# A change to a kernel

A Trainium2 kernel in Tile for eight cores. Each change is traced through the code before it is run; then its result is given, and at the end why.

## The inputs

From the reference program:

~~~python
D_MODEL = 2048
BATCH = 1
SEQ = 512
DEPTH = 1
RW_HEADS = 16
RW_HEAD = 64
RW_DIM = RW_HEADS * RW_HEAD
DECAY_LORA = 96
ICLR_LORA = 96
GATE_LORA = 256
GN_EPS = 64e-5
ATT_HEADS = 16
ATT_KV_HEADS = 4
ATT_GROUP = ATT_HEADS // ATT_KV_HEADS
ATT_HEAD = 64
ATT_Q_DIM = ATT_HEADS * ATT_HEAD
ATT_KV_DIM = ATT_KV_HEADS * ATT_HEAD
WINDOW = 128
BLOCK = 128
D_FF = 5632
CONV_W = 3
RMS_EPS = 1e-6
NEG_BIG = -1e30
RW_SHIFT_COLS = 3 * RW_DIM + DECAY_LORA + ICLR_LORA + GATE_LORA
ATT_COLS = ATT_Q_DIM + 2 * ATT_KV_DIM
GATE_COLS = 2 * D_MODEL
IN_COLS = RW_SHIFT_COLS + ATT_COLS + GATE_COLS
kernel_name = "hybrid_rwkv7_swa_gated_convffn"
_drawn_inputs = setup_float32
def setup_float32(seed: int = 0) -> dict:
    key = jax.random.key(0)
    ks = jax.random.split(key, 26)
    f32 = jnp.float32
    L = DEPTH
    nrm = lambda k, shape, s: jax.random.normal(k, shape, f32) * s
    return {
        "x": nrm(ks[0], (BATCH, SEQ, D_MODEL), 1.0),
        "norm1_g": 1.0 + nrm(ks[1], (L, D_MODEL), 0.02),
        "w_in": nrm(ks[2], (L, D_MODEL, IN_COLS), D_MODEL ** -0.5),
        "rw_mu": jax.random.uniform(ks[3], (L, RW_SHIFT_COLS), f32),
        "rw_w0": jax.random.uniform(ks[4], (L, RW_DIM), f32, -6.0, -1.0),
        "rw_w2": nrm(ks[5], (L, DECAY_LORA, RW_DIM), 0.1 * DECAY_LORA ** -0.5),
        "rw_a0": nrm(ks[6], (L, RW_DIM), 0.5),
        "rw_a2": nrm(ks[7], (L, ICLR_LORA, RW_DIM), ICLR_LORA ** -0.5),
        "rw_g2": nrm(ks[8], (L, GATE_LORA, RW_DIM), GATE_LORA ** -0.5),
        "rw_k_k": 0.85 + nrm(ks[9], (L, RW_DIM), 0.02),
        "rw_k_a": 1.0 + nrm(ks[10], (L, RW_DIM), 0.02),
        "rw_r_k": nrm(ks[11], (L, RW_HEADS, RW_HEAD), 0.1),
        "rw_gn_w": 1.0 + nrm(ks[12], (L, RW_DIM), 0.02),
        "rw_gn_b": nrm(ks[13], (L, RW_DIM), 0.02),
        "q_norm_g": 1.0 + nrm(ks[14], (L, ATT_HEAD), 0.02),
        "k_norm_g": 1.0 + nrm(ks[15], (L, ATT_HEAD), 0.02),
        "attn_sinks": nrm(ks[16], (L, ATT_HEADS), 0.5),
        "w_branch": nrm(ks[17], (L, RW_DIM + ATT_Q_DIM, D_MODEL), RW_DIM ** -0.5),
        "w_out": nrm(ks[18], (L, D_MODEL, D_MODEL), D_MODEL ** -0.5),
        "norm2_g": 1.0 + nrm(ks[19], (L, D_MODEL), 0.02),
        "w_up": nrm(ks[20], (L, D_MODEL, 2 * D_FF), D_MODEL ** -0.5),
        "conv_w": nrm(ks[21], (L, CONV_W, 2 * D_FF), CONV_W ** -0.5),
        "conv_b": nrm(ks[22], (L, 2 * D_FF), 0.02),
        "w_down": nrm(ks[23], (L, D_FF, D_MODEL), D_FF ** -0.5),
    }
def setup_float32(seed=0):
    import zlib
    import numpy as np
    out = dict(_drawn_inputs(seed))
    spreads = {}
    factors = {'norm1_g': 4.031,
     'rw_w2': 64.0,
     'rw_k_k': 200.0,
     'rw_k_a': 8.0,
     'rw_gn_w': 200.0,
     'rw_gn_b': 200.0,
     'q_norm_g': 200.0,
     'k_norm_g': 200.0,
     'attn_sinks': 31.4,
     'norm2_g': 32.272,
     'conv_b': 32.296}
    for name, (base, spread) in spreads.items():
        noise = np.random.default_rng([zlib.crc32(name.encode()), seed]).standard_normal(out[name].shape)
        drawn = base * np.exp(spread * noise) if base else spread * noise
        out[name] = __import__('jax').numpy.asarray(drawn.astype(out[name].dtype))
    for name, factor in factors.items():
        out[name] = (out[name] * factor).astype(out[name].dtype)
    return out
def setup_inputs():
    return {k: jnp.asarray(v).astype(jnp.bfloat16) for k, v in setup_float32(0).items()}
~~~

## The kernel

This version passes the check below.

~~~python
import math
import numpy as np
import ml_dtypes
import concourse.bass as bass
from concourse import mybir
BF = mybir.dt.bfloat16
F32 = mybir.dt.float32
ALU = mybir.AluOpType
ACT = mybir.ActivationFunctionType
AX = mybir.AxisListType
G8 = [list(range(8))]
CORES = ("core_a", "core_b", "hbm")
NEG = -1e30
T = 512
HT = 256
LN_C = -0.5 * math.exp(-0.5)
def input_shard_spec():
    last2 = (None, CORES)
    last3 = (None, None, CORES)
    mid3 = (None, CORES, None)
    return {
        "w_branch": last3, "w_out": last3, "w_down": last3,
        "rw_w0": last2, "rw_a0": last2, "rw_k_k": last2, "rw_k_a": last2,
        "rw_gn_w": last2, "rw_gn_b": last2, "rw_r_k": mid3,
        "rw_w2": last3, "rw_a2": last3, "rw_g2": last3,
        "attn_sinks": last2, "norm2_g": last2,
    }
def _consts():
    p = np.arange(128)
    same = (p[:, None] // 64) == (p[None, :] // 64)
    eye = np.eye(128)
    strict_t = (same & (p[:, None] < p[None, :])).astype(float)
    incl_t = (same & (p[:, None] <= p[None, :])).astype(float)
    strict = strict_t.T
    blk = same.astype(float)
    t64 = lambda m: m[:, 0:64] + m[:, 64:128]
    cb = np.concatenate(
        [eye, t64(strict_t), t64(incl_t), t64(strict_t), t64(incl_t), t64(strict), t64(eye), blk, eye - blk / 64.0,
         np.ones((128, 128)), blk[:, [0, 64]]],
        axis=1,
    ).astype(ml_dtypes.bfloat16)
    d = (128 + p[:, None] - np.arange(256)[None, :]).astype(np.float32)
    ok = (d >= 0) & (d < 128)
    slopes = np.exp2(-8.0 * np.arange(1, 17, dtype=np.float32) / 16).astype(np.float32)
    al = np.where(ok[None], -slopes[:, None, None] * d[None], np.float32(NEG)).astype(np.float32)
    al = al.reshape(8, 2, 128, 256).transpose(0, 2, 1, 3).reshape(8 * 128, 512).copy()
    return cb, al, eye.astype(np.float32)
def kernel(tc, ins, outs):
    nc = tc.nc
    V, S, P, TE, SY = nc.vector, nc.scalar, nc.gpsimd, nc.tensor, nc.sync
    pid = SY.partition_id()
    kvh = pid // 2
    cb_np, al_np, eye_np = _consts()
    cb_d = nc.inline_tensor(cb_np, name="constbf")
    al_d = nc.inline_tensor(al_np, name="alibi")
    ey_d = nc.inline_tensor(eye_np, name="eyef")
    win = ins["w_in"][0].rearrange("(k p) c -> p k c", p=128)
    wup = ins["w_up"][0].rearrange("(k p) c -> p k c", p=128)
    with (
        tc.sbuf_pool(name="keep", bufs=1) as kp,
        tc.psum_pool(name="mm", bufs=2) as pmm,
        tc.psum_pool(name="rw", bufs=4) as prw,
        tc.psum_pool(name="at", bufs=2) as pat,
        tc.manual_schedule(engines={mybir.EngineType.SP}),
    ):
        bp_cm = tc.sbuf_pool(name="big", bufs=1)
        bp = bp_cm.__enter__()
        def big(shape, dt, name, kb):
            return bp.tile(list(shape), dt, name=name, tag=name, offset=int(kb * 1024))
        def mmt(shape=(128, 512), dt=F32):
            return pmm.tile(list(shape), dt, tag="mm", name="mmps")
        def rwt(shape=(128, 512), dt=F32):
            return prw.tile(list(shape), dt, tag="rw", name="rwps")
        def att_t(shape=(128, 512), dt=F32):
            return pat.tile(list(shape), dt, tag="at", name="atps")
        cb = kp.tile([128, 898], BF, name="cb")
        ident_t = kp.tile([128, 128], BF, name="ident")
        ident = ident_t[:]
        mask4 = cb[:, 128:384].rearrange("p (a t) -> p a t", t=64)
        masklow, eyec, blk, center, ones, hsel = (
            cb[:, 384:448], cb[:, 448:512], cb[:, 512:640], cb[:, 640:768], cb[:, 768:896], cb[:, 896:898])
        eyef = kp.tile([128, 128], F32, name="eyef")
        vg = kp.tile([16, 128], BF, name="vg")
        va = kp.tile([16, 128], BF, name="va")
        vm = kp.tile([4, 128], BF, name="vm")
        V.memset(vm[:], 0.0)
        xs = big([128, 4, 2048], BF, "xs", 48)
        xr = ins["x"][0].rearrange("(t p) d -> p t d", p=128)
        w_l = big([128, 16, 56], BF, "w_l", 88)
        w_r = big([128, 16, 128], BF, "w_r", 94)
        w_k = big([128, 16, 128], BF, "w_k", 90)
        w_v = big([128, 16, 128], BF, "w_v", 98)
        w_q = big([128, 16, 128], BF, "w_q", 80)
        w_kv = big([128, 16, 128], BF, "w_kv", 84)
        lw2 = kp.tile([56, 2, 128], BF, name="lw2")
        la2 = kp.tile([56, 3, 128], BF, name="la2")
        lg2 = kp.tile([56, 5, 128], BF, name="lg2")
        V.memset(la2[:], 0.0)
        V.memset(lg2[:], 0.0)
        w2, a2, g2 = ins["rw_w2"][0], ins["rw_a2"][0], ins["rw_g2"][0]
        alb = kp.tile([128, 2, 256], F32, name="alb")
        snk = kp.tile([128, 2], BF, name="snk")
        xo = kp.tile([128, 4, 256], BF, name="xo")
        vb = kp.tile([44, 128], BF, name="vb")
        w_b = big([128, 16, 256], BF, "w_b", 24)
        w_o = big([128, 16, 256], BF, "w_o", 32)
        w_u0 = big([128, 8, 2, 704], BF, "w_u0", 114)
        tiny = [lambda o=o, i=i: SY.dma_start(out=o, in_=i) for o, i in [
            (lw2[:, 0, :], w2[0:56, :]), (lw2[0:40, 1, :], w2[56:96, :]),
            (va[0:1, :], ins["rw_w0"][:, :]), (va[1:2, :], ins["rw_a0"][:, :]),
            (va[2:3, :], ins["rw_k_k"][:, :]), (va[3:4, :], ins["rw_k_a"][:, :]),
            (la2[40:56, 0, :], a2[0:16, :]), (la2[:, 1, :], a2[16:72, :]), (la2[0:24, 2, :], a2[72:96, :]),
            (va[4:5, :], ins["rw_gn_w"][:, :]), (va[5:6, :], ins["rw_gn_b"][:, :]),
            (va[6:7, :], ins["rw_r_k"].rearrange("a h d -> a (h d)")),
            (va[7:9, :], ins["norm2_g"][0].rearrange("(k p) -> k p", p=128)),
            (va[9:10, 0:64], ins["q_norm_g"][:, :]), (va[9:10, 64:128], ins["q_norm_g"][:, :]),
            (va[10:11, 0:64], ins["k_norm_g"][:, :]), (va[10:11, 64:128], ins["k_norm_g"][:, :]),
            (lg2[24:56, 0, :], g2[0:32, :]), (lg2[:, 1:5, :], g2[32:256, :].rearrange("(j p) c -> p j c", p=56)),
        ]]
        def some(n):
            for _ in range(n):
                tiny.pop(0)()
        SY.dma_start(out=ident, in_=cb_d[:, 0:128])
        SY.dma_start(out=vg[:], in_=ins["norm1_g"][0].rearrange("(k p) -> k p", p=128))
        for c in range(2):
            for t in range(2):
                SY.dma_start(out=xs[:, t, c * 1024:c * 1024 + 1024], in_=xr[:, t, c * 1024:c * 1024 + 1024])
        SY.dma_start(out=vm[0:3, :],
                     in_=ins["rw_mu"][0, 0:3072].rearrange("(j c) -> j c", c=1024)[:, bass.ds(pid * 128, 128)])
        SY.dma_start(out=vm[3:4, 0:56], in_=ins["rw_mu"][:, bass.ds(pid * 56 + 3072, 56)])
        SY.dma_start(out=w_l[:], in_=win[:, :, bass.ds(pid * 56 + 3072, 56)])
        SY.dma_start(out=eyef[:], in_=ey_d[:, :])
        SY.dma_start(out=w_k[:], in_=win[:, :, bass.ds(pid * 128 + 1024, 128)])
        some(2)
        SY.dma_start(out=w_r[:], in_=win[:, :, bass.ds(pid * 128, 128)])
        some(2)
        SY.dma_start(out=w_v[:], in_=win[:, :, bass.ds(pid * 128 + 2048, 128)])
        some(2)
        SY.dma_start(out=cb[:, 128:], in_=cb_d[:, 128:])
        SY.dma_start(out=xs[:, 2, :], in_=xr[:, 2, :])
        some(2)
        SY.dma_start(out=xs[:, 3, :], in_=xr[:, 3, :])
        some(5)
        SY.dma_start(out=w_q[:], in_=win[:, :, bass.ds(pid * 128 + 3520, 128)])
        some(3)
        SY.dma_start(out=w_kv[:, :, 0:64], in_=win[:, :, bass.ds(kvh * 64 + 4544, 64)])
        some(3)
        SY.dma_start(out=w_kv[:, :, 64:128], in_=win[:, :, bass.ds(kvh * 64 + 4800, 64)])
        SY.dma_start(out=alb[:].rearrange("p a b -> p (a b)"), in_=al_d[bass.ds(pid * 128, 128), :])
        SY.dma_start(out=snk[:], in_=ins["attn_sinks"][0:1, :].broadcast_to([128, 2]))
        SY.dma_start(out=xo[:], in_=xr[:, :, bass.ds(pid * 256, 256)])
        cw, cbi = ins["conv_w"][0], ins["conv_b"][0]
        bulk = []
        def load(out, in_):
            d = SY.dma_start(out=out, in_=in_)
            if len(bulk) >= 3:
                tc.add_manual_dep(d.ins, bulk[-3].ins.name,
                                  mybir.DependencyInfo(mybir.DependencyClass.Sync, mybir.DependencyReason.DATA))
            bulk.append(d)
        def late_loads():
            for w, n in ((w_b, "w_branch"), (w_o, "w_out")):
                for q in range(2):
                    load(w[:, 8 * q:8 * q + 8, :], ins[n][0].rearrange("(k p) c -> p k c", p=128)[:, 8 * q:8 * q + 8, :])
            for q in range(4):
                for g in range(2):
                    load(w_u0[:, 2 * q:2 * q + 2, g, :], wup[:, 2 * q:2 * q + 2, bass.ds(pid * 704 + g * 5632, 704)])
            for j in range(3):
                for g in range(2):
                    SY.dma_start(out=vb[j * 10 + g * 5:j * 10 + g * 5 + 5, :],
                                 in_=cw[j, bass.ds(pid * 704 + g * 5632, 640)].rearrange("(m c) -> m c", c=128))
                    SY.dma_start(out=vb[40 + j:41 + j, g * 64:g * 64 + 64],
                                 in_=cw[j:j + 1, bass.ds(pid * 704 + g * 5632 + 640, 64)])
            for g in range(2):
                SY.dma_start(out=vb[30 + g * 5:35 + g * 5, :],
                             in_=cbi[bass.ds(pid * 704 + g * 5632, 640)].rearrange("(m c) -> m c", c=128))
                SY.dma_start(out=vb[43:44, g * 64:g * 64 + 64],
                             in_=ins["conv_b"][:, bass.ds(pid * 704 + g * 5632 + 640, 64)])
        vcol = kp.tile([128, 32], F32, name="vcol")
        vgp = att_t((128, 16), BF)
        TE.transpose(vgp[:], vg[:], ident[0:16, 0:16])
        V.tensor_copy(vcol[:, 0:16], vgp[:])
        g1 = lambda k: vcol[:, k:k + 1]
        rmask = kp.tile([128, HT], F32, name="rmask")
        P.memset(rmask[:], 1.0)
        P.memset(rmask[:].rearrange("p (c t) -> p c t", t=64)[:, :, 0:1], 0.0)
        hT = big([128, 16, T], BF, "hT", 64)
        rstd = kp.tile([128, T], F32, name="rstd")
        ssq = kp.tile([128, 4], F32, name="ssq")
        junk = big([128, 2048], BF, "junk", 106)
        mhalf = kp.tile([128, 8], F32, name="mhalf")
        V.memset(mhalf[:], -0.5)
        half = kp.tile([128, 1], F32, name="half")
        V.memset(half[:], 0.5)
        lnc = kp.tile([128, 1], F32, name="lnc")
        V.memset(lnc[:], LN_C)
        def rsq_bcast(src, n, scale, add, name, alloc=rwt):
            s = kp.tile([128, 8], F32, name="rsq", tag="rsq" + name, bufs=1)
            sv = s[:, 0:2 * n]
            V.tensor_scalar(sv, src, scale, add, op0=ALU.mult, op1=ALU.add)
            P.tensor_tensor(sv, sv, mhalf[:, 0:2 * n], op=ALU.pow)
            X = kp.tile([128, (n + 1) // 2, 2, 128], F32, name="rsx", tag="rsx" + name[0], bufs=1)
            w = 128 // min(n, 2)
            for i in range(0, n, 2):
                c = min(n, 2)
                V.tensor_copy(X[:, i // 2].rearrange("p j (d t) -> p j d t", t=w),
                              sv.rearrange("p (j n) -> p j n", n=n)[:, :, i:i + c].unsqueeze(3).to_broadcast([128, 2, c, w]))
            outp = []
            for i in range(0, n, 2):
                ps = alloc((128, 2, 128))
                for j in range(2):
                    TE.transpose(ps[:, j, :], X[:, i // 2, j, :], eyef[:])
                outp.append(ps[:].rearrange("p j t -> p (j t)"))
            return outp
        def xprep(h):
            for k4 in range(4):
                ps = att_t((128, 4, HT), BF)
                for kk in range(4):
                    for j in range(2):
                        TE.transpose(ps[:, kk, j * 128:(j + 1) * 128],
                                     xs[:, 2 * h + j, (4 * k4 + kk) * 128:(4 * k4 + kk + 1) * 128], ident)
                d = hT[:, 4 * k4:4 * k4 + 4, h * HT:(h + 1) * HT]
                if k4 % 2 == 0:
                    V.tensor_tensor(d, ps[:], vcol[:, 4 * k4:4 * k4 + 4].unsqueeze(2).to_broadcast([128, 4, HT]), op=ALU.mult)
                else:
                    for kk in range(4):
                        k = 4 * k4 + kk
                        S.activation(d[:, kk, :], ps[:, kk, :], ACT.Copy, scale=g1(k))
            for j in range(2):
                t = 2 * h + j
                S.activation(junk[:], xs[:, t, :], ACT.Square, accum_out=ssq[:, t:t + 1])
            (ps,) = rsq_bcast(ssq[:, 2 * h:2 * h + 2], 1, 1.0 / 2048, 1e-6, "x", att_t)
            S.copy(rstd[:, h * HT:(h + 1) * HT], ps)
        xprep(0)
        mu_r, mu_k, mu_v, _, w0, a0, k_k, k_a, gn_w, gn_b, r_k = [vcol[:, 16 + i:17 + i] for i in range(11)]
        mu_l = vcol[0:56, 19:20]
        n2g = lambda a: vcol[:, 27 + a:28 + a]
        kgain = vcol[:, 30:31]
        vx = kp.tile([128, 12], F32, name="vx")
        om_r, om_k, om_v, om_l = vx[:, 0:1], vx[:, 1:2], vx[:, 2:3], vx[0:56, 3:4]
        w0h, a0h, omka, qgain = vx[:, 4:5], vx[:, 5:6], vx[:, 6:7], vx[:, 7:8]
        vps = att_t((128, 4), BF)
        TE.transpose(vps[:], vm[:], ident[0:4, 0:4])
        V.tensor_copy(vcol[:, 16:20], vps[:])
        V.tensor_scalar(vx[:, 0:4], vcol[:, 16:20], -1.0, 1.0, op0=ALU.mult, op1=ALU.add)
        def vectors():
            vps = att_t((128, 11), BF)
            TE.transpose(vps[:], va[0:11, :], ident[0:11, 0:11])
            V.tensor_copy(vcol[:, 20:31], vps[:])
            V.tensor_scalar(vx[:, 4:6], vcol[:, 20:22], 0.5, None, op0=ALU.mult)
            V.tensor_scalar(vx[:, 6:7], k_a, -1.0, 1.0, op0=ALU.mult, op1=ALU.add)
            V.tensor_scalar(vx[:, 7:8], vcol[:, 29:30], 0.125, None, op0=ALU.mult)
        def zmm(w, h, m=128, off=0):
            ps = mmt((128, HT))
            for k in range(16):
                TE.matmul(ps[0:m, :], w[:, k, off:off + m], hT[:, k, h * HT:(h + 1) * HT], start=k == 0, stop=k == 15)
            return ps
        zlast = kp.tile([128, 5], F32, name="zlast")
        V.memset(zlast[:], 0.0)
        hs = lambda h: slice(h * HT, (h + 1) * HT)
        zshift = {n: [kp.tile([128, HT], F32 if n == "k" else BF, name=f"zs_{n}{h}") for h in range(2)] for n in "rkvl"}
        def zrw(n, w, h, mu, om, m=128):
            ps = zmm(w, h, m)
            z = kp.tile([128, 1 + HT], F32, name="zb", tag="zb", bufs=2)
            i = "rkvl".index(n)
            V.tensor_copy(z[0:m, 0:1], zlast[0:m, i if h else 4:(i if h else 4) + 1])
            V.tensor_tensor(z[0:m, 1:1 + HT], ps[0:m, :], rstd[0:m, hs(h)], op=ALU.mult)
            t = kp.tile([128, HT], F32, name="zt", tag="zt", bufs=2)
            S.activation(t[0:m, :], z[0:m, 1:1 + HT], ACT.Copy, scale=om)
            V.scalar_tensor_tensor(zshift[n][h][0:m, :], z[0:m, 0:HT], mu, t[0:m, :], op0=ALU.mult, op1=ALU.add)
            if not h:
                V.tensor_copy(zlast[0:m, i:i + 1], z[0:m, HT:HT + 1])
            return zshift[n][h]
        def gather(out, src, pat, stream):
            with tc.collective(replica_groups=G8, shared_outs=[out], sems=1, stream=stream) as cc:
                (recv,) = cc.sems
                inc = cc.remote_dma_broadcast_einops(out, src, remote_sem=recv, repeat=pat)
                cc.wait_inc(recv, inc, acquire=[out])
        lall = [big([56, 8, HT], BF, f"lall{h}", 4 * h) for h in range(2)]
        zr, zk, zv = {}, {}, {}
        def zstage(h):
            if h:
                xprep(h)
            zl = zrw("l", w_l, h, mu_l, om_l, 56)
            gather(lall[h][:], zl[0:56, :], "R p f -> S p R f", "l")
            zk[h] = zrw("k", w_k, h, mu_k, om_k)
            zr[h] = zrw("r", w_r, h, mu_r, om_r)
            zv[h] = zrw("v", w_v, h, mu_v, om_v)
        zstage(0)
        vectors()
        rp_cm = tc.sbuf_pool(name="rwkv", bufs=1)
        rp = rp_cm.__enter__()
        pb = kp.tile([128, 8, 65], F32, name="pb")
        V.memset(pb[:, :, 0:1], 1.0)
        MQ = kp.tile([128, 8, 2, 128], BF, name="MQ")
        P.memset(MQ[:], 0.0)
        Hs = [None] + [kp.tile([128, 128], BF, name=f"H{c}", tag="H", bufs=3) for c in range(1, 9)]
        omine = [kp.tile([128, 2, HT], BF, name=f"omine{h}") for h in range(2)]
        orw = [big([128, 8, HT], BF, f"orw{h}", 4 * h) for h in range(2)]
        oat = [big([128, 8, HT], BF, f"oat{h}", 8 + 4 * h) for h in range(2)]
        def rf(name, dt=F32, shape=(128, HT), bufs=1):
            return rp.tile(list(shape), dt, name=name, tag=name, bufs=bufs)
        def c4(ap):
            return ap.rearrange("p (c t) -> p c t", t=64)
        gcol = kp.tile([128, 1], F32, name="gcol")
        gcp = rwt((128, 1))
        for i in range(5):
            TE.matmul(gcp[:], lg2[:, i, :], ones[0:56, 0:1], start=i == 0, stop=i == 4)
        V.tensor_scalar(gcol[:], gcp[:], 0.5, None, op0=ALU.mult)
        def rwkv(h):
            la = lall[h]
            th = rf("th", BF, (56, 2, HT))
            S.activation(th[:], la[:, 0:2, :], ACT.Tanh)
            sg = big([56, 5, HT], BF, f"sg{h}", 44)
            S.activation(sg[:], la[:, 3:8, :], ACT.Tanh, scale=0.5)
            wa = rwt((128, 2, HT))
            TE.matmul(wa[:, 0, :], lw2[:, 0, :], th[:, 0, :], start=True, stop=False)
            TE.matmul(wa[:, 0, :], lw2[0:40, 1, :], th[0:40, 1, :], start=False, stop=True)
            TE.matmul(wa[:, 1, :], la2[:, 0, :], la[:, 1, :], start=True, stop=False)
            TE.matmul(wa[:, 1, :], la2[:, 1, :], la[:, 2, :], start=False, stop=False)
            TE.matmul(wa[:, 1, :], la2[0:24, 2, :], la[0:24, 3, :], start=False, stop=True)
            tw = rf("kb")
            S.activation(tw[:], wa[:, 0, :], ACT.Tanh, scale=0.5, bias=w0h)
            ta = rf("rn")
            S.activation(ta[:], wa[:, 1, :], ACT.Tanh, scale=0.5, bias=a0h)
            lw = rf("lw")
            S.activation(lw[:], tw[:], ACT.Identity, scale=LN_C, bias=lnc[:, 0:1])
            a = rf("a")
            S.activation(a[:], ta[:], ACT.Identity, scale=0.5, bias=half[:, 0:1])
            L = rf("L")
            V.tensor_tensor_scan(L[:], rmask[:], lw[:], 0.0, op0=ALU.mult, op1=ALU.add)
            pbh = pb[:, 4 * h:4 * h + 4, :]
            S.activation(pbh[:, :, 1:65], c4(L[:]), ACT.Exp)
            eN = rf("eN")
            S.activation(eN[:], L[:], ACT.Exp, scale=-1.0)
            Pc, Pp, Pt = pbh[:, :, 64:65], pbh[:, :, 0:64], pbh[:, :, 1:65]
            k, r, v = zk[h], zr[h], zv[h]
            sq = rf("sq", BF)
            S.activation(sq[:], k[:], ACT.Square, scale=k_k)
            ss = rwt((128, 2, 2))
            for j in range(2):
                TE.matmul(ss[:, j, :], sq[:, j * 128:(j + 1) * 128], hsel, start=True, stop=True)
            sm4 = rf("sm4", F32, (128, 4))
            V.tensor_scalar(sm4[:], ss[:].rearrange("p j d -> p (j d)"), 1e-24, None, op0=ALU.max)
            (rn,) = rsq_bcast(sm4[:], 2, 1.0, 0.0, "k")
            kkn = rf("kkn")
            V.scalar_tensor_tensor(kkn[:], k[:], k_k, rn, op0=ALU.mult, op1=ALU.mult)
            AR = big([128, 2, HT], BF, f"AR{h}", 46.5)
            V.scalar_tensor_tensor(c4(AR[:, 0, :]), c4(kkn[:]), -1.0, Pp, op0=ALU.mult, op1=ALU.mult)
            V.tensor_tensor(c4(AR[:, 1, :]), c4(r[:]), Pt, op=ALU.mult)
            kb = rf("kb")
            V.tensor_tensor(kb[:], kkn[:], a[:], op=ALU.mult)
            BK = big([128, 2, HT], F32, f"BK{h}", 108)
            V.tensor_tensor(BK[:, 0, :], kb[:], eN[:], op=ALU.mult)
            af = rf("lw")
            V.tensor_scalar(af[:], a[:], k_a, omka, op0=ALU.mult, op1=ALU.add)
            kp_ = rf("L")
            V.tensor_tensor(kp_[:], k[:], af[:], op=ALU.mult)
            V.tensor_tensor(BK[:, 1, :], kp_[:], eN[:], op=ALU.mult)
            BKb = big([128, 2, HT], BF, f"BKb{h}", 140)
            S.copy(BKb[:], BK[:])
            TMc = rf("TMc", BF, (128, 2, HT))
            for i in range(2):
                V.tensor_tensor(c4(TMc[:, i, :]), c4(BK[:, i, :]), Pc.to_broadcast([128, 4, 64]), op=ALU.mult)
            rk = rf("rk", BF)
            V.scalar_tensor_tensor(rk[:], r[:], r_k, kp_[:], op0=ALU.mult, op1=ALU.mult)
            bps = rwt((128, HT))
            TE.matmul(bps[:], blk, rk[:], start=True, stop=True)
            bon = rf("bon")
            V.tensor_tensor(bon[:], bps[:], v[:], op=ALU.mult)
            V.tensor_scalar(bon[:], bon[:], gn_b, None, op0=ALU.add)
            gps = rwt((128, HT))
            for i in range(5):
                m = slice(0, 56)
                TE.matmul(gps[:], lg2[m, i, :], sg[m, i, :], start=i == 0, stop=i == 4)
            gt = rf("gt", BF)
            S.activation(gt[:], gps[:], ACT.Identity, scale=0.5, bias=gcol[:])
            tmp = rwt((128, 2, 4, 128), BF)
            for j in range(2):
                TE.transpose(tmp[:, j, 0, :], AR[:, 0, j * 128:(j + 1) * 128], ident)
                for i in range(3):
                    src = TMc[:, i, :] if i < 2 else v[:]
                    TE.transpose(tmp[:, j, 1 + i, :], src[:, j * 128:(j + 1) * 128], ident)
            TM = big([128, 2, 4, 128], BF, f"TM{h}", 106)
            S.copy(TM[:], tmp[:])
            units = [(2 * j + hd, j, hd, c) for j in range(2) for hd in range(2) for c in range(2)]
            sl = lambda i: slice(i * 64, i * 64 + 64)
            tok = lambda j, c: slice(j * 128 + c * 64, j * 128 + c * 64 + 64)
            AT = big([128, 4, 4, 64], BF, f"AT{h}", 136)
            N = [rf("N", BF, (128, 4, 64), bufs=2)] + [None] * 5
            Nt = [None] * 5
            for hd in range(2):
                ps = rwt((128, 2, 4, 64))
                nps = rwt((128, 2, 64))
                for u, j, hh, c in units:
                    if hh != hd:
                        continue
                    ts = tok(j, c)
                    ar = AR[sl(hd), :, ts]
                    TE.matmul(ps[sl(c), j, 0:2, :], BKb[sl(hd), 0, ts], ar, start=True, stop=True)
                    TE.matmul(ps[sl(c), j, 2:4, :], BKb[sl(hd), 1, ts], ar, start=True, stop=True)
                    TE.matmul(nps[sl(c), j, :], AR[sl(hd), 0, ts], BKb[sl(hd), 0, ts], start=True, stop=True)
                V.tensor_tensor(AT[:, hd::2, :, :], ps[:], mask4.unsqueeze(1).to_broadcast([128, 2, 4, 64]), op=ALU.mult)
                V.tensor_tensor(N[0][:, hd::2, :], nps[:], masklow.unsqueeze(1).to_broadcast([128, 2, 64]), op=ALU.mult)
            Nt[0] = AT[:, :, 0, :]
            St = rf("S", BF, (128, 4, 64), bufs=2)
            V.tensor_tensor(St[:], Nt[0], eyec.unsqueeze(1).to_broadcast([128, 4, 64]), op=ALU.add)
            for lv in range(1, 6):
                p1 = rwt((128, 4, 64))
                for u, j, hd, c in units:
                    TE.matmul(p1[sl(c), u, :], Nt[lv - 1][sl(c), u, :], N[lv - 1][sl(c), u, :], start=True, stop=True)
                N[lv] = rf("N", BF, (128, 4, 64), bufs=2)
                S.copy(N[lv][:], p1[:])
                if lv < 5:
                    p2 = rwt((128, 4, 64))
                    for u, j, hd, c in units:
                        TE.matmul(p2[sl(c), u, :], N[lv - 1][sl(c), u, :], Nt[lv - 1][sl(c), u, :], start=True, stop=True)
                    Nt[lv] = rf("Nt", BF, (128, 4, 64), bufs=2)
                    V.tensor_copy(Nt[lv][:], p2[:])
                p3 = rwt((128, 4, 64))
                for u, j, hd, c in units:
                    TE.matmul(p3[sl(c), u, :], N[lv][sl(c), u, :], St[sl(c), u, :], start=True, stop=True)
                S2 = rf("S", BF, (128, 4, 64), bufs=2)
                V.tensor_tensor(S2[:], p3[:], St[:], op=ALU.add)
                St = S2
            akv_ps = rwt((128, 4, 64))
            for u, j, hd, c in units:
                TE.matmul(akv_ps[sl(c), u, :], AT[sl(c), u, 2, :], TM[sl(c), j, 3, sl(hd)], start=True, stop=True)
            akv = rf("akv", BF, (128, 4, 64))
            S.copy(akv[:], akv_ps[:])
            wz_ps = rwt((128, 4, 2, 64))
            for u, j, hd, c in units:
                TE.matmul(wz_ps[sl(c), u, 0, :], St[sl(c), u, :], TM[sl(c), j, 0, sl(hd)], start=True, stop=True)
                TE.matmul(wz_ps[sl(c), u, 1, :], St[sl(c), u, :], akv[sl(c), u, :], start=True, stop=True)
            WZ = rf("WZ", BF, (128, 4, 2, 64))
            S.copy(WZ[:], wz_ps[:])
            for c in range(2):
                rows = slice(c * 64, c * 64 + 64)
                mq = rwt((128, 2, 2, 64))
                for u in range(4):
                    j, hd = u // 2, u % 2
                    o = slice(hd * 64, hd * 64 + 64)
                    TE.matmul(mq[o, j, 0, :], WZ[rows, u, 0, :], TM[rows, j, 1, o], start=True, stop=True)
                    TE.matmul(mq[o, j, 1, :], TM[rows, j, 1, o], WZ[rows, u, 1, :], start=True, stop=False)
                    TE.matmul(mq[o, j, 1, :], TM[rows, j, 2, o], TM[rows, j, 3, o], start=False, stop=True)
                for hd in range(2):
                    o = slice(hd * 64, hd * 64 + 64)
                    dst = MQ[o, 4 * h + c:4 * h + 4:2, :, o]
                    if hd:
                        S.copy(dst, mq[o])
                    else:
                        V.tensor_copy(dst, mq[o])
            Rp = rf("Rp", BF, (128, 2, 128))
            yps = []
            for c in range(2):
                rps = rwt((128, 2, 64))
                for u, j, hd, cc in units:
                    if cc == c:
                        TE.matmul(rps[sl(hd), j, :], WZ[sl(c), u, 0, :], AT[sl(c), u, 1, :], start=True, stop=True)
                V.tensor_tensor(Rp[:, :, sl(c)], rps[:], AR[:, 1, :].rearrange("p (j t) -> p j t", t=128)[:, :, sl(c)], op=ALU.add)
            for c in range(2):
                yps.append(rwt((128, 2, 64)))
                for u, j, hd, cc in units:
                    if cc == c:
                        TE.matmul(yps[c][sl(hd), j, :], WZ[sl(c), u, 1, :], AT[sl(c), u, 1, :], start=j == 0, stop=False, skip_group_check=True)
                        TE.matmul(yps[c][sl(hd), j, :], TM[sl(c), j, 3, sl(hd)], AT[sl(c), u, 3, :], start=False, stop=False, skip_group_check=True)
            for c in range(4):
                g = 4 * h + c
                if g == 0:
                    V.tensor_copy(Hs[1][:], MQ[:, 0, 1, :])
                    continue
                TE.matmul(yps[c % 2][:, c // 2, :], Hs[g][:], Rp[:, c // 2, sl(c % 2)], start=False, stop=c // 2 == 1,
                          skip_group_check=True)
                if g < 7:
                    hp = rwt((128, 128))
                    TE.matmul(hp[:], MQ[:, g, 0, :], Hs[g][:], start=True, stop=True)
                    hq = rf("hq", F32, (128, 128), bufs=2)
                    V.scalar_tensor_tensor(hq[:], Hs[g][:], pb[:, g, 64:65], MQ[:, g, 1, :], op0=ALU.mult, op1=ALU.add)
                    V.tensor_tensor(Hs[g + 1][:], hp[:], hq[:], op=ALU.add)
            yb = rf("sq", BF)
            for c in range(2):
                S.copy(yb[:].rearrange("p (j c t) -> p j c t", j=2, c=2)[:, :, c, :], yps[c][:])
            yd = rwt((128, HT))
            TE.matmul(yd[:], center, yb[:], start=True, stop=True)
            ydf = rf("kb")
            V.tensor_copy(ydf[:], yd[:])
            ysq = rf("rk", BF)
            S.activation(ysq[:], yd[:], ACT.Square)
            yv = rwt((128, 2, 2))
            for j in range(2):
                TE.matmul(yv[:, j, :], ysq[:, j * 128:(j + 1) * 128], hsel, start=True, stop=True)
            (yr,) = rsq_bcast(yv[:].rearrange("p j d -> p (j d)"), 2, 1.0 / 64, 64e-5, "ky")
            yn = rf("kkn")
            V.tensor_tensor(yn[:], ydf[:], yr, op=ALU.mult)
            V.scalar_tensor_tensor(yn[:], yn[:], gn_w, bon[:], op0=ALU.mult, op1=ALU.add)
            V.tensor_tensor(omine[h][:, 0, :], yn[:], gt[:], op=ALU.mult)
            gather(orw[h][:], omine[h][:, 0, :], "R p f -> S p R f", f"o{h}")
        rwkv(0)
        zstage(1)
        w_g = big([128, 16, 512], BF, "w_g", 48)
        for g, base in ((0, 5056), (1, 7104)):
            for q in range(2):
                load(w_g[:, 8 * q:8 * q + 8, g * 256:g * 256 + 256], win[:, 8 * q:8 * q + 8, bass.ds(pid * 256 + base, 256)])
        late_loads()
        kn = big([128, T], BF, "kn", 23)
        vtm = rp.tile([128, 4, 64], BF, name="vtm")
        snkf = rp.tile([128, 2], F32, name="snkf")
        V.tensor_copy(snkf[:], snk[:])
        def att(h):
            ps = zmm(w_q, h)
            qz = big([128, HT], F32, f"qz{h}", 20)
            V.tensor_tensor(qz[:], ps[:], rstd[:, hs(h)], op=ALU.mult)
            ps = zmm(w_kv, h)
            kz = big([128, HT], F32, f"kz{h}", 21)
            V.tensor_tensor(kz[0:64, :], ps[0:64, :], rstd[0:64, hs(h)], op=ALU.mult)
            V.tensor_tensor(kz[64:128, :], ps[0:64, :], rstd[0:64, hs(h)], op=ALU.mult)
            vz = rf("vz", BF, bufs=2)
            V.tensor_tensor(vz[64:128, :], ps[64:128, :], rstd[64:128, hs(h)], op=ALU.mult)
            sqk = big([128, 2, HT], BF, f"sqk{h}", 22)
            S.activation(sqk[:, 0, :], qz[:], ACT.Square)
            S.activation(sqk[:, 1, :], kz[:], ACT.Square)
            ms = att_t((128, 2, 2, 2))
            for j in range(2):
                for b in range(2):
                    TE.matmul(ms[:, j, b, :], sqk[:, b, j * 128:(j + 1) * 128], hsel, start=True, stop=True)
            rqk = rsq_bcast(ms[:].rearrange("p j b d -> p (j b d)"), 4, 1.0 / 64, 1e-6, "q", att_t)
            qn = rf("qn", BF)
            V.scalar_tensor_tensor(qn[:], qz[:], qgain, rqk[0], op0=ALU.mult, op1=ALU.mult)
            V.scalar_tensor_tensor(kn[:, hs(h)], kz[:], kgain, rqk[1], op0=ALU.mult, op1=ALU.mult)
            vp = att_t((128, 2, 64), BF)
            for j in range(2):
                TE.transpose(vp[:, j, :], vz[64:128, j * 128:(j + 1) * 128], ident[64:128, 64:128])
            S.copy(vtm[:, 2 * h:2 * h + 2, :], vp[:])
            sc = big([128, 4, 256], F32, f"sc{h}", 16)
            mx = rf("mx", F32, (128, 4))
            den = rf("den", F32, (128, 4))
            pT = big([128, 4, 2, 128], BF, f"pT{h}", 110)
            pr = big([128, 4, 256], BF, f"pr{h}", 112)
            for u in range(4):
                j, hd = u // 2, u % 2
                n = 2 * h + j
                lo = 0 if n else 128
                rows = slice(hd * 64, hd * 64 + 64)
                ps = att_t((128, 256))
                TE.matmul(ps[:, lo:256], qn[rows, j * 128:(j + 1) * 128], kn[rows, n * 128 - 128 + lo:(n + 1) * 128], start=True, stop=True)
                V.tensor_tensor(sc[:, u, lo:], ps[:, lo:], alb[:, hd, lo:], op=ALU.add)
                V.reduce_max(mx[:, u:u + 1], sc[:, u, lo:], axis=AX.X)
            mxa = rf("mxa", F32, (128, 2, 2))
            V.tensor_tensor(mxa[:], mx[:].rearrange("p (j d) -> p j d", d=2), snkf[:].unsqueeze(1).to_broadcast([128, 2, 2]), op=ALU.max)
            nm = rf("nm", F32, (128, 4))
            V.tensor_scalar(nm[:], mxa[:].rearrange("p j d -> p (j d)"), -1.0, None, op0=ALU.mult)
            es = rf("es", F32, (128, 2, 2))
            V.tensor_tensor(es[:], snkf[:].unsqueeze(1).to_broadcast([128, 2, 2]), mxa[:], op=ALU.subtract)
            S.activation(es[:], es[:], ACT.Exp)
            for u in range(4):
                n = 2 * h + u // 2
                lo = 0 if n else 128
                S.activation(pr[:, u, lo:], sc[:, u, lo:], ACT.Exp, bias=nm[:, u:u + 1], accum_out=den[:, u:u + 1])
            V.tensor_tensor(den[:], den[:], es[:].rearrange("p j d -> p (j d)"), op=ALU.add)
            V.reciprocal(den[:], den[:])
            pT_ps = att_t((128, 4, 2, 128), BF)
            for u in range(4):
                n = 2 * h + u // 2
                lo = 0 if n else 128
                V.tensor_scalar(pr[:, u, lo:], pr[:, u, lo:], den[:, u:u + 1], None, op0=ALU.mult)
                for b in range(2):
                    if n or b:
                        TE.transpose(pT_ps[:, u, b, :], pr[:, u, b * 128:(b + 1) * 128], ident)
            if h:
                S.copy(pT[:], pT_ps[:])
            else:
                S.copy(pT[:, 0:2, 1, :], pT_ps[:, 0:2, 1, :])
                S.copy(pT[:, 2:4], pT_ps[:, 2:4])
            op = att_t((128, 2, 128))
            for u in range(4):
                j, hd = u // 2, u % 2
                n = 2 * h + j
                o = slice(hd * 64, hd * 64 + 64)
                if n:
                    TE.matmul(op[o, j, :], vtm[:, n - 1, :], pT[:, u, 0, :], start=True, stop=False)
                TE.matmul(op[o, j, :], vtm[:, n, :], pT[:, u, 1, :], start=n == 0, stop=True)
            S.copy(omine[h][:, 1, :], op[:].rearrange("p j t -> p (j t)"))
            gather(oat[h][:], omine[h][:, 1, :], "R p f -> S p R f", f"a{h}")
        gts = [big([128, 4, HT], BF, f"gts{h}", 40 + 2 * h) for h in range(2)]
        def gates(h):
            for m in range(4):
                ps = zmm(w_g, h, 128, m * 128)
                gz = kp.tile([128, HT], F32, name="gz", tag="zt", bufs=2)
                V.tensor_tensor(gz[:], ps[:], rstd[:, hs(h)], op=ALU.mult)
                S.activation(gz[:], gz[:], ACT.Tanh, scale=0.5)
                S.activation(gts[h][:, m, :], gz[:], ACT.Identity, scale=0.5, bias=half[:, 0:1])
        ymine = [big([128, 2, HT], BF, f"ymine{h}", 138 if h else 80) for h in range(2)]
        yall = []
        hmine = [big([128, 2, HT], BF, f"hmine{h}", 139 if h else 82) for h in range(2)]
        hall = []
        x1T = [kp.tile([128, 2, HT], BF, name=f"x1T{h}") for h in range(2)]
        rstd2 = [kp.tile([128, HT], F32, name=f"rstd2_{h}") for h in range(2)]
        def branch(h):
            for m in range(2):
                acc = []
                for b, src in ((1, oat[h]), (0, orw[h])):
                    ps = mmt((128, HT))
                    for k in range(8):
                        TE.matmul(ps[:], w_b[:, b * 8 + k, m * 128:(m + 1) * 128], src[:, k, :], start=k == 0, stop=k == 7)
                    t = kp.tile([128, HT], F32, name="bt", tag="bt", bufs=2)
                    V.tensor_tensor(t[:], gts[h][:, 2 * b + m, :], ps[:], op=ALU.mult)
                    acc.append(t)
                V.tensor_tensor(ymine[h][:, m, :], acc[0][:], acc[1][:], op=ALU.add)
            yall.append(big([128, 8, 2, HT], BF, f"yall{h}", 16))
            gather(yall[h][:], ymine[h][:], "R p a f -> S p R a f", f"o{h}")
        def outp(h):
            sqx = kp.tile([128, 2, HT], BF, name="sqx", tag="sqx", bufs=1)
            for m in range(2):
                ps = mmt((128, HT))
                for k in range(16):
                    TE.matmul(ps[:], w_o[:, k, m * 128:(m + 1) * 128], yall[h][:, k // 2, k % 2, :], start=k == 0, stop=k == 15)
                    if k == 0:
                        for j in range(2):
                            TE.matmul(ps[:, j * 128:(j + 1) * 128], xo[:, 2 * h + j, m * 128:(m + 1) * 128], ident,
                                      start=False, stop=False)
                V.tensor_scalar(hmine[h][:, m, :], ps[:], n2g(m), None, op0=ALU.mult)
                S.activation(sqx[:, m, :], ps[:], ACT.Square)
                S.copy(x1T[h][:, m, :], ps[:])
            hall.append(big([128, 8, 2, HT], BF, f"hall{h}", 48 + 8 * h))
            gather(hall[h][:], hmine[h][:], "R p a f -> S p R a f", f"o{h}")
            sp = att_t((128, 2))
            for j in range(2):
                for m in range(2):
                    TE.matmul(sp[:, j:j + 1], sqx[:, m, j * 128:(j + 1) * 128], ones[:, 0:1], start=m == 0, stop=m == 1)
            sm = kp.tile([128, 2], F32, name="sm", tag="sm", bufs=2)
            V.tensor_copy(sm[:], sp[:])
            sall = kp.tile([128, 8, 2], F32, name="sall", tag="sall", bufs=2)
            gather(sall[:], sm[:], "R p f -> S p R f", f"s{h}")
            ssum = kp.tile([128, 2], F32, name="ssum", tag="ssum", bufs=2)
            V.reduce_sum(ssum[:], sall[:].rearrange("p r f -> p f r"), axis=AX.X)
            (ps,) = rsq_bcast(ssum[:], 1, 1.0 / 2048, 1e-6, "x2", att_t)
            S.copy(rstd2[h][:], ps)
        att(0)
        gates(0)
        rwkv(1)
        att(1)
        branch(0)
        gates(1)
        outp(0)
        rp_cm.__exit__(None, None, None)
        w_u1 = big([128, 8, 2, 704], BF, "w_u1", 84)
        for q in range(4):
            for g in range(2):
                load(w_u1[:, 2 * q:2 * q + 2, g, :], wup[:, 8 + 2 * q:10 + 2 * q, bass.ds(pid * 704 + g * 5632, 704)])
        w_uk = lambda k: (w_u0 if k < 8 else w_u1)[:, k % 8]
        w_mix = big([128, 16, 2, 64], BF, "w_mix", 106)
        fp_cm = tc.sbuf_pool(name="ffn", bufs=1, reuse_waits="tile")
        fp = fp_cm.__enter__()
        vcb = fp.tile([128, 44], F32, name="vcb")
        vps2 = rwt((128, 44), BF)
        TE.transpose(vps2[:], vb[:], ident[0:44, 0:44])
        V.tensor_copy(vcb[:], vps2[:])
        def cvec(j, m):
            if m == 10:
                c = 40 + j
            else:
                c = j * 10 + m
            return vcb[:, c:c + 1]
        halo = fp.tile([128, 11, 2], BF, name="halo")
        fmine = [fp.tile([128, 6, HT], BF, name=f"fmine{h}") for h in range(2)]
        fall = [big([128, 8, 5, HT], BF, f"fall{h}", 24 if h else 64) for h in range(2)]
        frem = [big([64, 8, HT], BF, f"frem{h}", 44 if h else 110) for h in range(2)]
        def conv(m, h):
            ps = mmt((128, HT))
            for k in range(16):
                kr, ka = k // 2, k % 2
                rhs = hall[h][:, kr, ka, :]
                if m < 10:
                    TE.matmul(ps[:], w_uk(k)[:, m // 5, (m % 5) * 128:(m % 5 + 1) * 128], rhs, start=k == 0, stop=k == 15)
                else:
                    TE.matmul(ps[:], w_mix[:, k, :, :].rearrange("p g c -> p (g c)"), rhs, start=k == 0, stop=k == 15)
            u = fp.tile([128, 2 + HT], BF, name="u", tag="u", bufs=6)
            if h:
                V.tensor_copy(u[:, 0:2], halo[:, m, :])
            else:
                V.memset(u[:, 0:2], 0.0)
            V.tensor_tensor(u[:, 2:], ps[:], rstd2[h][:], op=ALU.mult)
            if h == 0:
                V.tensor_copy(halo[:, m, :], u[:, HT:])
            c = fp.tile([128, HT], BF, name="cv", tag="cv", bufs=4)
            c2 = fp.tile([128, HT], F32, name="cv2", tag="cv2", bufs=4)
            S.activation(c2[:], u[:, 2:], ACT.Identity, scale=cvec(2, m), bias=cvec(3, m))
            V.scalar_tensor_tensor(c2[:], u[:, 1:1 + HT], cvec(1, m), c2[:], op0=ALU.mult, op1=ALU.add)
            V.scalar_tensor_tensor(c[:], u[:, 0:HT], cvec(0, m), c2[:], op0=ALU.mult, op1=ALU.add)
            return c
        def up(h, hooks):
            for i in range(6):
                if i < 5:
                    cv = conv(i, h)
                    cg = conv(5 + i, h)
                    s = fp.tile([128, HT], BF, name="sl", tag="sl", bufs=2)
                    S.activation(s[:], cg[:], ACT.Silu)
                    V.tensor_tensor(fmine[h][:, i, :], s[:], cv[:], op=ALU.mult)
                else:
                    if h == 0:
                        V.tensor_copy(w_mix[:, 0:8], w_u0[:, :, :, 640:704])
                        V.tensor_copy(w_mix[:, 8:16], w_u1[:, :, :, 640:704])
                    c = conv(10, h)
                    s = fp.tile([128, HT], BF, name="sl", tag="sl", bufs=2)
                    S.activation(s[0:64, :], c[64:128, :], ACT.Silu)
                    V.tensor_tensor(fmine[h][0:64, 5, :], s[0:64, :], c[0:64, :], op=ALU.mult)
                if i == 2:
                    gather(fall[h][:, :, 0:3, :], fmine[h][:, 0:3, :], "R p a f -> S p R a f", f"f{h}")
                if i == 4:
                    gather(fall[h][:, :, 3:5, :], fmine[h][:, 3:5, :], "R p a f -> S p R a f", f"f{h}")
                if i == 5:
                    gather(frem[h][:], fmine[h][0:64, 5, :], "R p f -> S p R f", f"f{h}")
                if i in hooks:
                    hooks[i]()
        up(0, {1: lambda: branch(1), 3: lambda: outp(1)})
        w_d = big([128, 8, 6, 256], BF, "w_d", 0)
        wdr = ins["w_down"][0].rearrange("(r q) c -> q r c", r=8)
        for i in range(5):
            load(w_d[:, :, i, :], wdr[i * 128:(i + 1) * 128])
        load(w_d[0:64, :, 5, :], wdr[640:704])
        up(1, {})
        oall = []
        out = outs[0][0].rearrange("(t p) c -> p t c", p=128)
        def down(h):
            for j in range(2):
                t = 2 * h + j
                ts = slice(j * 128, (j + 1) * 128)
                ps = rwt((128, 256))
                for a in range(2):
                    TE.matmul(ps[:, a * 128:(a + 1) * 128], x1T[h][:, a, ts], ident, start=a == 0, stop=False, skip_group_check=True)
                for i in range(5):
                    for r in range(8):
                        TE.matmul(ps[:], fall[h][:, r, i, ts], w_d[:, r, i, :], start=False, stop=False, skip_group_check=True)
                for r in range(8):
                    TE.matmul(ps[:], frem[h][:, r, ts], w_d[0:64, r, 5, :], start=False, stop=r == 7, skip_group_check=True)
                om = fp.tile([128, 256], BF, name="om", tag="om", bufs=4)
                V.tensor_copy(om[:], ps[:])
                oall.append(big([128, 8, 256], BF, f"oall{t}", 48 + 4 * t))
                gather(oall[t][:], om[:], "R p f -> S p R f", "d")
                SY.dma_start(out=out[:, t, :], in_=oall[t][:].rearrange("p r f -> p (r f)"))
        for h in range(2):
            down(h)
        fp_cm.__exit__(None, None, None)
        bp_cm.__exit__(None, None, None)
~~~

## The check

Each version is built for the chip and then run in the instruction-level simulator with its race detector on. The run must end, and the outputs must be finite and agree with the reference within bounds. A version can fail by a data race, a semaphore race, a deadlock, NaN or inf, wrong values, a read of memory that it has not written, or a refusal by the build. The simulator fills memory that was never written with NaN and refuses most reads of bytes that still belong to an earlier tile. Tile gives a tile its slot at its first write; tiles of one tag take their slots in the order in which the code first writes them, while other ready work may be reordered; a deadlock over slots is found when the kernel is built.

## Change 1, to the kernel above

~~~diff
--- before.py
+++ after.py
@@ -81,7 +81,8 @@
             cb[:, 384:448], cb[:, 448:512], cb[:, 512:640], cb[:, 640:768], cb[:, 768:896], cb[:, 896:898])
         eyef = kp.tile([128, 128], F32, name="eyef")
         vg = kp.tile([16, 128], BF, name="vg")
-        va = kp.tile([16, 128], BF, name="va")
+        va = kp.tile([7, 128], BF, name="va")
+        vn = kp.tile([4, 128], BF, name="vn")
         vm = kp.tile([4, 128], BF, name="vm")
         V.memset(vm[:], 0.0)
         xs = big([128, 4, 2048], BF, "xs", 48)
@@ -112,10 +113,10 @@
             (la2[40:56, 0, :], a2[0:16, :]), (la2[:, 1, :], a2[16:72, :]), (la2[0:24, 2, :], a2[72:96, :]),
             (va[4:5, :], ins["rw_gn_w"][:, :]), (va[5:6, :], ins["rw_gn_b"][:, :]),
             (va[6:7, :], ins["rw_r_k"].rearrange("a h d -> a (h d)")),
-            (va[7:9, :], ins["norm2_g"][0].rearrange("(k p) -> k p", p=128)),
-            (va[9:10, 0:64], ins["q_norm_g"][:, :]), (va[9:10, 64:128], ins["q_norm_g"][:, :]),
-            (va[10:11, 0:64], ins["k_norm_g"][:, :]), (va[10:11, 64:128], ins["k_norm_g"][:, :]),
             (lg2[24:56, 0, :], g2[0:32, :]), (lg2[:, 1:5, :], g2[32:256, :].rearrange("(j p) c -> p j c", p=56)),
+            (vn[0:2, :], ins["norm2_g"][0].rearrange("(k p) -> k p", p=128)),
+            (vn[2:3, 0:64], ins["q_norm_g"][:, :]), (vn[2:3, 64:128], ins["q_norm_g"][:, :]),
+            (vn[3:4, 0:64], ins["k_norm_g"][:, :]), (vn[3:4, 64:128], ins["k_norm_g"][:, :]),
         ]]
         def some(n):
             for _ in range(n):
@@ -138,13 +139,13 @@
         some(2)
         SY.dma_start(out=cb[:, 128:], in_=cb_d[:, 128:])
         SY.dma_start(out=xs[:, 2, :], in_=xr[:, 2, :])
-        some(2)
+        some(3)
         SY.dma_start(out=xs[:, 3, :], in_=xr[:, 3, :])
-        some(5)
+        some(4)
         SY.dma_start(out=w_q[:], in_=win[:, :, bass.ds(pid * 128 + 3520, 128)])
         some(3)
         SY.dma_start(out=w_kv[:, :, 0:64], in_=win[:, :, bass.ds(kvh * 64 + 4544, 64)])
-        some(3)
+        some(2)
         SY.dma_start(out=w_kv[:, :, 64:128], in_=win[:, :, bass.ds(kvh * 64 + 4800, 64)])
         SY.dma_start(out=alb[:].rearrange("p a b -> p (a b)"), in_=al_d[bass.ds(pid * 128, 128), :])
         SY.dma_start(out=snk[:], in_=ins["attn_sinks"][0:1, :].broadcast_to([128, 2]))
@@ -185,7 +186,8 @@
         P.memset(rmask[:].rearrange("p (c t) -> p c t", t=64)[:, :, 0:1], 0.0)
         hT = big([128, 16, T], BF, "hT", 64)
         rstd = kp.tile([128, T], F32, name="rstd")
-        ssq = kp.tile([128, 4], F32, name="ssq")
+        ssq = kp.tile([128, 4, 2], F32, name="ssq")
+        ssm = kp.tile([128, 4], F32, name="ssm")
         junk = big([128, 2048], BF, "junk", 106)
         mhalf = kp.tile([128, 8], F32, name="mhalf")
         V.memset(mhalf[:], -0.5)
@@ -227,8 +229,11 @@
                         S.activation(d[:, kk, :], ps[:, kk, :], ACT.Copy, scale=g1(k))
             for j in range(2):
                 t = 2 * h + j
-                S.activation(junk[:], xs[:, t, :], ACT.Square, accum_out=ssq[:, t:t + 1])
-            (ps,) = rsq_bcast(ssq[:, 2 * h:2 * h + 2], 1, 1.0 / 2048, 1e-6, "x", att_t)
+                for c in range(2):
+                    S.activation(junk[:, c * 1024:c * 1024 + 1024], xs[:, t, c * 1024:c * 1024 + 1024], ACT.Square,
+                                 accum_out=ssq[:, t, c:c + 1])
+            V.tensor_tensor(ssm[:, 2 * h:2 * h + 2], ssq[:, 2 * h:2 * h + 2, 0], ssq[:, 2 * h:2 * h + 2, 1], op=ALU.add)
+            (ps,) = rsq_bcast(ssm[:, 2 * h:2 * h + 2], 1, 1.0 / 2048, 1e-6, "x", att_t)
             S.copy(rstd[:, h * HT:(h + 1) * HT], ps)
         xprep(0)
         mu_r, mu_k, mu_v, _, w0, a0, k_k, k_a, gn_w, gn_b, r_k = [vcol[:, 16 + i:17 + i] for i in range(11)]
@@ -243,11 +248,15 @@
         V.tensor_copy(vcol[:, 16:20], vps[:])
         V.tensor_scalar(vx[:, 0:4], vcol[:, 16:20], -1.0, 1.0, op0=ALU.mult, op1=ALU.add)
         def vectors():
-            vps = att_t((128, 11), BF)
-            TE.transpose(vps[:], va[0:11, :], ident[0:11, 0:11])
-            V.tensor_copy(vcol[:, 20:31], vps[:])
+            vps = att_t((128, 7), BF)
+            TE.transpose(vps[:], va[0:7, :], ident[0:7, 0:7])
+            V.tensor_copy(vcol[:, 20:27], vps[:])
             V.tensor_scalar(vx[:, 4:6], vcol[:, 20:22], 0.5, None, op0=ALU.mult)
             V.tensor_scalar(vx[:, 6:7], k_a, -1.0, 1.0, op0=ALU.mult, op1=ALU.add)
+        def vectors2():
+            vps = att_t((128, 4), BF)
+            TE.transpose(vps[:], vn[:], ident[0:4, 0:4])
+            V.tensor_copy(vcol[:, 27:31], vps[:])
             V.tensor_scalar(vx[:, 7:8], vcol[:, 29:30], 0.125, None, op0=ALU.mult)
         def zmm(w, h, m=128, off=0):
             ps = mmt((128, HT))
@@ -634,6 +643,7 @@
             V.reduce_sum(ssum[:], sall[:].rearrange("p r f -> p f r"), axis=AX.X)
             (ps,) = rsq_bcast(ssum[:], 1, 1.0 / 2048, 1e-6, "x2", att_t)
             S.copy(rstd2[h][:], ps)
+        vectors2()
         att(0)
         gates(0)
         rwkv(1)
~~~

### Trace

1. Hunks in order.
 - `va` shrinks from 16 to 7 rows, and a new tile `vn` [4,128] BF joins `kp`.
 - The `tiny` list drops its `va[7:11]` entries. It puts the two `lg2` loads earlier and ends with five loads into `vn`.
 - The `some(...)` counts change: 2 to 3, 5 to 4, and 3 to 2.
 - `ssq` becomes [128,4,2], and a new `ssm` [128,4] F32 joins it.
 - `xprep` squares each x row tile in two halves of 1024, then adds the two sums on VectorE.
 - `vectors` transposes 7 rows into `vcol[:, 20:27]`. A new `vectors2` transposes `vn` into `vcol[:, 27:31]`.
 - `vectors2()` is called just before `att(0)`.

2. Tiles. `va[0:7]` receives w0, a0, k_k, k_a, gn_w, gn_b and r_k in rows 0 to 6, one DMA each. That is exactly 7 rows, so nothing is written past the smaller tile. `vn` adds 256 bytes of row, and `ssq`/`ssm` add 32 bytes before padding. The growth is small.

3. The `tiny` list, by index:
 - 0, 1: `lw2`.
 - 2 to 5: `va` rows 0 to 3.
 - 6 to 8: `la2`.
 - 9, 10: gn_w and gn_b.
 - 11: r_k.
 - 12, 13: `lg2`.
 - 14: `vn[0:2]`.
 - 15, 16: the two halves of `vn[2:3]`.
 - 17, 18: `vn[3:4, 0:64]` and `vn[3:4, 64:128]`.

 That makes 19 entries. The old list also had 19: 2+2+2+3+2+1+1+2+2+2.

4. Do the calls still drain 19? Each entry is a lambda, and it issues its DMA only when `tiny.pop(0)()` runs inside `some`.
 - Old calls, in code order: 2 (after `w_k`), 2 (after `w_r`), 2 (after `w_v`), 2 (after `xs[:, 2]`), 5, 3, 3. The sum is 19.
 - New calls: 2, 2, 2, 3, 4, 3, 2. The sum is 18.

 The changes are +1, -1 and -1, a net of -1. So is one load left out?

5. Running the new calls by index: 0-1, 2-3, 4-5, then 6-8 after `xs[:, 2]`, 9-12 after `xs[:, 3]`, 13-15 after `w_q`, and 16-17 after the first `w_kv` half. Index 18 stays in the list. That entry is `(vn[3:4, 64:128], ins["k_norm_g"][:, :])`. No later line of the kernel calls `some` or touches `tiny`. `late_loads` uses `load` and its own `SY.dma_start` calls, which write `w_b`, `w_o`, `w_u0` and `vb`, never `vn`.

6. Could those bytes be filled otherwise? `vm`, `la2` and `lg2` are cleared by `V.memset` before their partial loads; `vn` has no memset. It is a fresh tile in `kp` (bufs=1) under its own name, so no earlier round of the tag wrote it either. Row 3, columns 64 to 127 (128 bytes) are never written.

7. Who reads them? `vectors2` runs `TE.transpose(vps[:], vn[:], ident[0:4, 0:4])`, which takes all four rows and all 128 columns. The Trainium skill's tensor-engine page describes the transpose as a matmul with the data as one operand, so every element of `vn[3, 64:128]` is an input. The read takes unwritten bytes on every schedule: no DMA exists that could be waited for. The other six vn half-rows are written by indices 14 to 17, and Tile orders those DMAs ahead of the transpose.

8. Consequence if the read is let through: `vps[64:128, 3]` goes to `vcol[64:128, 30]`, which is `kgain`. In `att(0)`, `kn[:, hs(h)]` gets `kz * kgain * rqk[1]`, so rows 64 to 127 of `kn` become NaN. The `hd = 1` scores read `kn[rows, ...]` with rows 64 to 127, and the NaN spreads through softmax into `omine` and the outputs. This comes after the read itself.

9. The remaining places. `S.activation(..., accum_out=ssq[:, t, c:c + 1])` runs for (t,c) = (0,0), (0,1), (1,0), (1,1) at h=0 and t=2,3 at h=1. All eight columns are written before the add that uses them: at h=0 the add reads `ssq[:, 0:2, 0]` and `ssq[:, 0:2, 1]`, both [128,2] with stride 2, into `ssm[:, 0:2]`. Both inputs are SBUF tensors starting at partition 0, so the quadrants match. `rsq_bcast` takes `ssm[:, 2*h:2*h+2]` with n=1, so `sv` is 2 wide, as before. `junk` is written in disjoint halves and never read.

10. Is `vectors` sound with 7 rows? The identity slice [7,7] matches the 7 input partitions, and `vps` (128,7) goes to `vcol[:, 20:27]`, 7 columns. The last odd 2-byte slot zeroes the half-word after it, which lies in the padding of its own bank and is read by nobody. `w0` to `r_k` sit at columns 20 to 26, so `w0h`, `a0h` and `omka` have their sources.

11. Does the move to `vectors2` leave a reader ahead of it? `qgain` and `kgain` are first read in `att(0)`, and `n2g` (columns 27, 28) first in `outp(0)`; both come after `vectors2()` in code. `rwkv(0)` reads only columns up to 26. The `at` tag's slot for the new `vps` is freed by its copy, so no slot cycle appears. `lg2`, moved to indices 12 and 13, is issued with nothing dependent on the missing call.

12. Weighing: the squared-sum split, the 7-row transpose and the moved call hold up. The counts of `some` do not: they drain 18 of 19 loads, so the second half of k_norm_g never reaches `vn`, and the `vectors2` transpose reads 128 bytes that nothing wrote. This is certain on every schedule. The forecast is a failure at that read of unwritten memory, met before its NaN could show up in `kn` or an output.

Verdict before the run: it reads memory that it has not written, or goes out of bounds (chance of passing: 3 in 100).

### Result

The version produced NaN or inf.

~~~text
concourse.bass_interp.WorkerFailure: Worker process crashed during simulation: 1 (exit code 1), 2 (exit code 1), 3 (exit code 1), 4 (exit code 1), 5 (exit code 1), 6 (exit code 1), 7 (exit code 1), 8 (exit code 1)
Worker 1 raised bass_rust.NonfiniteError: atps_1025 has 64 nan elements, 12.5%
(The other workers' errors are in this exception's `raised`, and on stderr.)
~~~

## Trying a fix

Steps 5 to 8 found this fault. The message's `atps_1025` fits the (128, 4) `vps` of `vectors2`: 64 NaN elements of 512 are 12.5%, namely `vps[64:128, 3]`. The repair must issue the nineteenth `tiny` load; `some(3)` at its last call does so.

~~~diff
--- before.py
+++ after.py
@@ -146,5 +146,5 @@
         some(3)
         SY.dma_start(out=w_kv[:, :, 0:64], in_=win[:, :, bass.ds(kvh * 64 + 4544, 64)])
-        some(2)
+        some(3)
         SY.dma_start(out=w_kv[:, :, 64:128], in_=win[:, :, bass.ds(kvh * 64 + 4800, 64)])
         SY.dma_start(out=alb[:].rearrange("p a b -> p (a b)"), in_=al_d[bass.ds(pid * 128, 128), :])
~~~

The counts become 2, 2, 2, 3, 4, 3 and 3, which sum to 19 and match the list, so no `pop` meets an empty list and `vn[3:4, 64:128]` is loaded before the transpose. No tile is added, so space is unchanged. The run stopped before `att(0)` and the FFN could finish, so a later fault could still be hidden, but the columns of `vcol` and the halves of `ssq` recount correctly. Chance of passing: 95 in 100.

The patched version passed the check.

The run confirms that issuing the load left in the list clears the NaN and that nothing it had hidden fails the check; the patched version was not run on a chip. The patch cures the fault and keeps all of change 1, giving up only the lower count at that call. The 18th and 19th loads now both precede the second `w_kv` half. `some(5)` after `xs[:, 3]` would mend it as well. The split `ssq` sum was not tested alone.

## Why change 1 failed

The deciding rule is in the code: an entry of `tiny` becomes a DMA only when `some` pops it, so the counts have to add up to the length of the list. Before the change the calls drained every entry, so all of `va[0:11]` was written before `vectors` transposed it.

On a chip there would be harm too (not run): `vcol[:, 30:31]` is `kgain`, and `V.scalar_tensor_tensor(kn[:, hs(h)], kz[:], kgain, rqk[1], op0=ALU.mult, op1=ALU.mult)` would scale rows 64 to 127 of `kn`, the keys of the second head, by whatever those bytes held.

The trace in hindsight. The forecast named the right fault, but its class, a read of unwritten memory, is not the one reported, which is NaN or inf. Steps 4 and 5 decided it and hold. The error shows in the transpose's PSUM tile, before `kn`, and the message speaks of NaN there rather than of a refused read, which step 12's "a failure at that read of unwritten memory" had expected. The run stopped before the consequences that step 8 draws.

Step 7 is false in "The other six vn half-rows": index 14 fills four half-rows and 15 to 17 three, so seven are written and one is not. Step 12 is false in "the second half of k_norm_g": `k_norm_g` has 64 values, both entries load all of them, and what is missing is their second copy, in `vn[3:4, 64:128]`. That the patched version passes bears out, for the simulator, what steps 9 to 11 say of the split `ssq` sum, the 7-row transpose and the moved call of `vectors2`, taken together.

To carry over. When a change regroups a list of deferred loads that counted calls drain, add up the counts against the list length, and check that every part of every row that a transpose reads has an issued writer: here row 3 of `vn` had a writer for its first half only.
